# A change to a kernel

A Trainium2 kernel in raw Bass. Each change is traced through the code before it is run; then its result is given, and at the end why.

## The inputs

From the reference program:

~~~python
D_MODEL = 1024
BATCH = 1
SEQ = 256
DEPTH = 1
CHUNK = 64
POOL_GROUPS = 4
POOL_WINDOWS = (2, 4, 8, 16)
POOL_WIDTH = D_MODEL // 2
POOL_GROUP_DIM = POOL_WIDTH // POOL_GROUPS
SB_HEAD_DIM = 64
SB_HEADS = D_MODEL // 128
SB_WIDTH = SB_HEADS * SB_HEAD_DIM
SB_BLOCK = 128
MEM_LEN = 256
X_HEADS = 4
X_HEAD_DIM = D_MODEL // 16
X_WIDTH = X_HEADS * X_HEAD_DIM
N_BRANCHES = 3
D_FF = -(-8 * D_MODEL // (3 * 256)) * 256
RMS_EPS = 1e-6
IN_WIDTH = POOL_WIDTH + 3 * SB_WIDTH + X_WIDTH + N_BRANCHES * D_MODEL
HEAD_DIM = 64
MOBA_HEADS = 8
MOBA_BLOCK = 256
MOBA_TOPK = 3
DSA_HEADS = 8
DSA_MAX_TOPK = 256
IDX_HEADS = 8
IDX_DIM = 64
N_GROUPS = 4
EXPERTS_PER_GROUP = 8
N_EXPERTS = N_GROUPS * EXPERTS_PER_GROUP
EXPERT_TOPK = 2
EXPERT_FF = 512
DISPATCH_BLOCK = 256
Q_CHUNK = 128
ROPE_THETA = 10000.0
NEG = -1e30
MOBA_WIDTH = MOBA_HEADS * HEAD_DIM
DSA_WIDTH = DSA_HEADS * HEAD_DIM
IDX_SCALE = (IDX_HEADS * IDX_DIM) ** -0.5
IN_COLS = sum(IN_SIZES)
def setup_inputs(seed=0):
    out = dict(first_inputs(seed))
    for name, value in second_inputs(seed + 1).items():
        if name != "x":
            out[name + "_2"] = value
    return out
def setup_inputs(seed=0):
    import zlib
    import numpy as np
    out = dict(_drawn_inputs(seed))
    spreads = {}
    factors = {'pool_scale': 2.792,
     'norm_mem': 6.942,
     'norm_ffn_post': 3.063,
     'g_mix_2': 4.26,
     'g_ffn_2': 4.033,
     'b_group_2': 8.0,
     'b_expert_2': 16.01,
     'g_final_2': 8.093}
    for name, (base, spread) in spreads.items():
        noise = np.random.default_rng([zlib.crc32(name.encode()), seed]).standard_normal(out[name].shape)
        drawn = base * np.exp(spread * noise) if base else spread * noise
        out[name] = __import__('jax').numpy.asarray(drawn.astype(out[name].dtype))
    for name, factor in factors.items():
        out[name] = (out[name] * factor).astype(out[name].dtype)
    return out
~~~

## The kernel

This version passes the check below. Parts that the changes do not touch are left out, as marked.

~~~python
import numpy as np
import concourse.bass as bass
from concourse import mybir
F32 = mybir.dt.float32
F32R = mybir.dt.float32r
I32 = mybir.dt.int32
ACT = mybir.ActivationFunctionType
ALU = mybir.AluOpType
AX = mybir.AxisListType
P = 128
T = 256
TB = T // P
D = 1024
KC = D // P
# ... lines 15 to 18 left out
UNIT = 2048
UC = 256
EPS = 1e-6
NEG = -1e30
TAKEN = -3e38
PAD = -2.5e38
TOPK = T // 4
GROUPS, PER_GROUP = 4, 8
# ... lines 27 to 33 stand in the diff
TABLE = {}
_at = 0
for _name, _n in (("ident", P), ("before", P), ("later", P), ("rotate", P), ("keep", CAUSAL), ("hide", CAUSAL),
                  ("cos", 2 * T), ("sin", 2 * T), ("slot", SLOTS), ("rev", EXPERTS), ("revg", GROUPS), ("steps", 8)):
    TABLE[_name] = (_at, _at + _n)
    _at += _n
TABLE_W = _at
def make_table():
# ... lines 42 to 57 left out
    put("hide", np.where(np.concatenate([j <= i, np.ones((P, P), bool), j <= i], 1), 0.0, NEG))
# ... lines 59 to 64 left out
    put("revg", GROUPS - np.arange(GROUPS)[None, :])
# ... lines 66 to 78 left out
def unit_plan(a):
    units = []
    def add(name, w, c0, kc=KC, cols=UC, k0=0, **more):
        src = w[k0 * P:(k0 + kc) * P, c0:c0 + cols].rearrange("(c p) n -> p c n", p=P)
        units.append(dict(name=name, src=[(0, cols, src)], kc=kc, cols=cols, **more))
    kv, w_in = a["w_mem_kv"][0], a["w_in"][0]
    def add_wide(name, w, c0, p=0, **more):
        for j in range(2):
            add(name, w, c0, kc=KC // 2, cols=2 * UC, k0=KC // 2 * j, form="W", j=j, p=p, **more)
    for name, c0, n, f in (("p", 0, 2, "W"), ("q", 512, 2, "B"), ("k", 1024, 2, "B"), ("v", 1536, 2, "W"),
# ... lines 89 to 92 left out
        for j in range(n):
            add(name, w_in, c0 + UC * j, form=f, j=j)
    add("mk", kv, 0, form="B")
    add("mv", kv, UC, form="A")
# ... lines 97 to 99 left out
    for b, j, n in ((0, 0, 2), (0, 2, 2), (2, 0, 4), (1, 0, 2), (1, 2, 2)):
        w, kc, o0 = branches[b]
        add("merge", a[w][0], UC * j, kc=kc, cols=UC * n, form="M", js=range(j, j + n), b=b, o0=o0)
# ... lines 103 to 105 left out
    def add_down(i):
        src = down[i * UC:(i + 1) * UC, :].rearrange("(c p) n -> p c n", p=P)
        units.append(dict(name="down", src=[(0, D, src)], kc=2, cols=D, form="F", i=i))
    for i in range(FF // UC):
        add("g", up, UC * i, form="B", i=i)
        add("u", up, FF + UC * i, form="B", i=i)
# ... lines 112 to 116 left out
    units.append(dict(name="kiwi", kc=KC, cols=136, form="K",
                      src=[(0, DH, src[:, :, 3584:3584 + DH]), (DH, 136, src[:, :, 3584:3656])]))
    for name, c0, f in (("qi", 3072, "B"), ("kb", 2048, "B"), ("qb", 1536, "B"), ("vb", 2560, "W"),
# ... lines 120 to 123 left out
        for j in range(2):
            add(name, w2, c0 + UC * j, form=f, j=j)
    for p in range(4):
        add_wide("gate2", w2, 3656 + 2 * UC * p, p)
    for b, (w, o0) in enumerate((("w_proj_a_2", 0), ("w_proj_b_2", 4))):
        for j in (0, 2):
            add("merge", a[w][0], UC * j, kc=4, cols=2 * UC, form="M", js=range(j, j + 2), b=b, o0=o0)
# ... lines 131 to 234 left out
def layers_kernel(nc, a, table, windows, out):
# ... lines 236 to 264 left out
    gain_rows = [put(f"gain_row{i}", [P, D], F32) for i in range(2)]
# ... lines 266 to 270 left out
    stat = put("stat", [P, 8, 8], F32)
    sq_part = put("sq_part", [P, TB, 4], F32)
# ... lines 273 to 340 left out
    n3g = nc.alloc_sbuf_tensor_at("n3g", [P, TB, KC, P], F32, offset=tab_at + 4 * TABLE["later"][0])
# ... lines 342 to 360 left out
    pick_g = moe("pick_g", [P, TB, GROUPS])
# ... lines 362 to 366 left out
    one_hot = moe("one_hot", [P, TB, P])
# ... lines 368 to 370 left out
    xg = moe("xg", [P, KC, P])
# ... lines 372 to 374 left out
    ps = nc.alloc_psum_tensor("ps", [P, 8, 512], F32)
# ... lines 376 to 403 left out
    even_w, odd_w = ([even_w3[:, :, :] if s is None else slots(s, b) for s, b in zip(at3, (KC, KC, 4))]
                     for at3 in SLOT_OF)
    fourth_w = [extra_w1[:, :, :], extra_w3[:, :, :], even_w[2]]
    third_w = [t[:, :, :].rearrange("p s (c n) -> p (s c) n", c=b // 2) for t, b in zip(third, (KC, KC, 4))]
    def sem(name):
        return nc.alloc_semaphore(name)
# ... lines 410 to 421 left out
    sq_ready, y_half, sq_half = sem("sq_part_ready"), sem("ffn_y_half"), sem("ffn_sq_half")
# ... lines 423 to 432 left out
    sum_hi, n3_ready = sem("merge_hi"), sem("n3_ready")
    piece_done, piece_out = sem("merge_piece_done"), sem("merge_piece_out")
    two_sum, pool_sum, dve_sum = sem("two_branch_sum"), sem("pool_merge_sum"), sem("dve_merge_sum")
    hg_ready, route_T, route_out = sem("hg_ready"), sem("route_T"), sem("route_out")
    vec_T = sem("vec_T")
    sq_done, mean_done, root_done, norm_T = (sem(n) for n in ("sq_done", "mean_done", "rstd_done", "norm_T"))
    pool_w, pool_mixed, pool_p, pool_out = (sem(n) for n in ("pool_w", "pool_mixed", "pool_p", "pool_out"))
    z_done, prep_done, exp_done, mid_ready, mid_done, expo_ready, a_done, right_ready, o_done, pair_out = (
        sem(n) for n in ("z_done", "prep_done", "exp_done", "mid_ready", "mid_done", "expo_ready", "a_done",
                         "right_ready", "o_done", "pair_out"))
# ... lines 443 to 451 left out
    landed_w = [[sem(f"{parity}_w{n}") for n in (1, 3, 2)] for parity in ("even", "odd")]
    first_half = [sem(f"first_half_w{n}") for n in (1, 3, 2)]
    in_fourth = [sem(f"fourth_w{n}_in") for n in (1, 3, 2)]
    in_third3 = [sem(f"third_w{n}_in") for n in (1, 3, 2)]
    route_in, route_exp = sem("route_in"), sem("route_exp")
# ... lines 457 to 463 stand in the diff
    seeded, logit_part = sem("residual_seeded"), sem("logit_part")
    sq_low, gain_high, sq_all = sem("final_sq_low"), sem("final_gain_high"), sem("final_sq_all")
    comb_done = sem("comb_done")
    fin_gain, fin_out = sem("final_gain"), sem("final_out")
    fin_ready = [sem("final_ready0"), sem("final_ready1")]
# ... lines 469 to 473 left out
    def wait_out(eng, u, half=1):
# ... lines 475 to 504 left out
    norm_event, post_event, moe_event, last_event = (0, 1, 3, 5), (2, 4), 6, 7
    out0, out20 = first["out"], first["out2"]
    mean_turn = {event: n + 1 for n, event in enumerate((0, 1, 3, 5, 6, 7))}
# ... lines 508 to 522 left out
    def _(sp):
        def load(u):
            if u >= 3:
                sp.wait_ge(lo_ready, u - 2)
            kc, cols = units[u]["kc"], units[u]["cols"]
            dst = ring[:, u % 3, 0:kc * cols].rearrange("p (c n) -> p c n", c=kc)
            for c0, c1, src in units[u]["src"]:
                sp.dma_start(dst[:, :, c0:c1], src).then_inc(landed[u % 3], 16)
        for tb in range(TB):
            sp.dma_start(h[:, tb, :], a["x"][0, P * tb:P * tb + P, :]).then_inc(in_x[tb], 16)
        for u in range(2):
            dst = ring[:, u, :].rearrange("p (c n) -> p c n", c=KC // 2)
            for half, landing in enumerate((half_in[u], landed[u])):
                part = slice(2 * half, 2 * half + 2)
                sp.dma_start(dst[:, part, :], units[u]["src"][0][2][:, part, :]).then_inc(landing, 16)
# ... lines 538 to 544 left out
        with sp.Fori(2, NF - 1) as i:
            addresses = [sp.snap(i * UC), sp.snap(i * UC + FF), sp.snap(i * 2 - 2)]
            freed = [sp.snap(i * 3 + (S2 - 3 + j - 2)) for j in range(3)]
            for j in range(3):
                s = (S2 + j) % 3
                sp.wait_ge(lo_ready, freed[j])
                if j < 2:
                    dst = ring[:, s, :].rearrange("p (c n) -> p c n", c=KC)
                    src = up_v[:, :, bass.ds(addresses[j], UC)]
                else:
                    dst = ring[:, s, :].rearrange("p (c n) -> p c n", c=2)
                    src = down_v[:, bass.ds(addresses[j], 2), :]
                sp.dma_start(dst, src).then_inc(landed[s], 16)
        w1, w3, w2 = a["w1_2"][0], a["w3_2"][0], a["w2_2"][0]
        sources = (w1.rearrange("e (p c) f -> p e c f", c=KC), w3.rearrange("e (p c) f -> p e c f", c=KC),
                   w2.rearrange("e (p c) n -> p e c n", c=4))
# ... lines 561 to 571 stand in the diff
                half_load(0, 0)
            elif u == second_merge + 2:
                half_load(0, 1)
            elif u == second_merge + 3:
                sp.wait_ge(unit_done, second_merge)
                half_load(1, 0)
            elif u == out20:
                half_load(1, 1)
            load(u)
            if u in (out20, out20 + 1):
                if u == out20:
                    sp.wait_ge(o_done, 28)
                half_load(2, u - out20)
        sp.wait_ge(unit_done, out20)
        expert_load(3, fourth_w, 0, in_fourth[0])
        sp.wait_ge(sum_T, 8)
        expert_load(1, odd_w, 0, landed_w[1][0])
        sp.wait_ge(lo_ready, U - 2)
        expert_load(1, odd_w, 1, landed_w[1][1])
        sp.wait_ge(unit_done, U - 2)
        expert_load(2, third_w, 0, in_third3[0])
        sp.wait_ge(lo_ready, U)
        expert_load(1, odd_w, 2, landed_w[1][2])
        sp.wait_ge(unit_done, U - 1)
        expert_load(2, third_w, 1, in_third3[1])
        sp.wait_ge(unit_done, U)
        expert_load(2, third_w, 2, in_third3[2])
        sp.wait_ge(route_T, 4)
        sp.wait_ge(sq_ready, 4)
# ... lines 601 to 608 stand in the diff
        expert_load(3, fourth_w, 2, in_fourth[2])
        for which in range(3):
            sp.wait_ge((e_w1, e_up, e_y)[which], 2)
            expert_load(5, odd_w, which, landed_w[1][which])
        sp.wait_ge(e_w1, 3)
        expert_load(6, third_w, 0, in_third3[0])
        sp.wait_ge(e_y, 4)
        expert_load(4, even_w, 2, landed_w[0][2])
        for which in (1, 2):
            expert_load(6, third_w, which, in_third3[which])
        for which in range(3):
            sp.wait_ge((e_w1, e_up, e_y)[which], 6)
            expert_load(7, odd_w, which, landed_w[1][which])
        def stream(pass_, lo_pair):
            with sp.Fori(lo_pair, EXPERTS // 2) as i:
                for odd in range(2):
                    e = sp.snap(i * 2 + odd)
                    used = sp.snap(i * 2 + (pass_ * EXPERTS + odd - 1))
                    for which in range(3):
                        sp.wait_ge((e_w1, e_up, e_y)[which], used)
                        expert_load(e, (even_w, odd_w)[odd], which, landed_w[odd][which])
# ... lines 630 to 636 left out
        for tb in range(TB):
# ... lines 638 to 641 left out
    def _(pool):
        nc.gpsimd.memset(minus_half[:, :], -0.5).then_inc(half_ready, 1)
        pool.wait_ge(half_ready, 1)
        def row_load(i, v):
            pool.dma_start(gain_rows[i][:, :], v.partition_broadcast(P)).then_inc(in_gain[i], 16)
        def inverse_root(n):
            pool.wait_ge(mean_done, mean_turn[n])
            nc.gpsimd.tensor_tensor(stat[:, n, 6:8], stat[:, n, 2:4], minus_half[:, :], ALU.pow)\
                .then_inc(root_done, 1)
        def inverse_root_by_block(n):
            event = post_event[n]
            for tb in range(TB):
                pool.wait_ge(post_mean, TB * n + tb + 1)
                nc.gpsimd.tensor_tensor(stat[:, event, 6 + tb:7 + tb], stat[:, event, 2 + tb:3 + tb],
# ... lines 656 to 663 left out
        def add_branch(g, b, j, ended, m):
            total = g[:, 2 * j:2 * j + 2, :].rearrange("p a b -> p (a b)")
            part = g[:, 8 * b + 2 * j:8 * b + 2 * j + 2, :].rearrange("p a b -> p (a b)")
            pool.wait_ge(piece_out, m + 1)
            nc.gpsimd.tensor_tensor(total, total, part, ALU.add).then_inc(ended, 1)
# ... lines 669 to 677 left out
        for c0, n, w, b in ((0, GROUPS, "w_group_2", "b_group_2"), (GROUPS, EXPERTS, "w_expert_2", "b_expert_2")):
# ... lines 679 to 695 left out
    def _(pe):
        mm = nc.tensor.matmul
        def three(dst, l_hi, l_lo, r_hi, r_lo, start, stop):
            mm(dst, l_hi, r_hi, start=start, stop=False)
            mm(dst, l_hi, r_lo, start=False, stop=False)
            return mm(dst, l_lo, r_hi, start=False, stop=stop)
        def unit(u):
            x = units[u]
            kc, cols, s = x["kc"], x["cols"], u % 3
            hi = w_hi[:, s, 0:kc * cols].rearrange("p (c n) -> p c n", c=kc)
            lo = w_lo[:, s, 0:kc * cols].rearrange("p (c n) -> p c n", c=kc)
# ... lines 707 to 779 left out
        def dense(x, bank, hi, lo, part_ready=None):
            kc, cols = x["kc"], x["cols"]
# ... lines 782 to 838 left out
        def row(n):
            pe.wait_ge(root_done, mean_turn[norm_event[n]])
# ... lines 841 to 941 left out
        for step, *arg in plan:
# ... lines 943 to 974 left out
            elif step == "pool_window":
# ... lines 976 to 978 left out
                for g in range(4):
                    dst = ps[:, 6, T * g:T * g + T] if g < 2 else ps[:, 7, T * (g - 2):T * (g - 2) + T]
                    col = slice(P * g, P * g + P)
                    mm(dst, p_tok[:, 0, col], win[:, g, 0:T], start=True, stop=False)
                    last = mm(dst[:, P:T], p_tok[:, 1, col], win[:, g, T:CAUSAL], start=False, stop=True)
                last.then_inc(pool_w, 1)
            elif step == "pool_mix":
# ... lines 986 to 988 left out
                for g in range(4):
                    dst = ps[:, 6, T * g:T * g + T] if g < 2 else ps[:, 7, T * (g - 2):T * (g - 2) + T]
                    last = mm(dst, pool_w_sb[:, g, :], mixed[:, g, :], start=True, stop=True)
# ... lines 992 to 1016 left out
            elif step == "rope":
# ... lines 1018 to 1022 left out
                mm(ps[:, 7, 0:n], const("rotate"), prob_b[r % 2][:, 0:n], start=True, stop=True)\
                    .then_inc(rot_done, 1)
            elif step == "index":
                pe.wait_ge(rope_done, 3)
                for i in (arg[0], arg[0] + 1):
# ... lines 1028 to 1031 left out
                    mm(ps[:, bank, 0:P], q[:, 0:P], kk[:, 0:P], start=True, stop=True)
                    mm(ps[:, bank, P:CAUSAL], q[:, P:T], kk, start=True, stop=True).then_inc(ix_z, 1)
# ... lines 1034 to 1046 left out
        keep_warm(CHOICE_WARM, 5)
        pe.wait_ge(route_sel, 1)
        mm(ps[:, 4, 0:2 * EXPERTS], const("before"), chosen[:, :, :].rearrange("p b e -> p (b e)"), start=True,
           stop=False)
        mm(ps[:, 4, EXPERTS:2 * EXPERTS], ones[:, :], chosen[:, 0, :], start=False, stop=True).then_inc(rank_done, 1)
        mm(ps[:, 7, 0:EXPERTS], ones[:, :], chosen[:, 0, :], start=True, stop=False)
        mm(ps[:, 7, 0:EXPERTS], ones[:, :], chosen[:, 1, :], start=False, stop=True).then_inc(count_done, 1)
        def quad_body(q):
            looped = not isinstance(q, int)
# ... lines 1056 to 1067 stand in the diff
                if looped:
                    arrived = pe.snap(q * 32 + 8 * (e - 2 + e % 2)) if e % 2 == 0 else pe.snap(q * 32 + 8 * (e - 1))
                    return (even_w, odd_w)[e % 2], landed_w[e % 2], arrived
                if q == 0:
                    return ((even_w, odd_w, third_w, fourth_w)[e],
                            (landed_w[0], landed_w[1], in_third3, in_fourth)[e], 16)
                return ((even_w, odd_w, third_w, odd_w)[e],
                        (landed_w[0], landed_w[1], in_third3, landed_w[1])[e], (32, 32, 32, 48)[e])
            def spread_gates():
                pe.wait_ge(hot_ready, q + 1)
                for e in range(QUAD):
                    for tb in range(TB):
                        at_e = T * (e % 2) + P * tb
                        for g in range(4):
                            last = mm(ps[SLOTS * g:SLOTS * g + SLOTS, 4 + e // 2, at_e:at_e + P],
# ... lines 1083 to 1085 left out
            def add_to_tokens(e):
                if e == 0:
                    pe.wait_ge(gt_ready, q + 1)
                    pe.wait_ge(gt_rest, q + 1)
                    if not looped and q == 0:
                        pe.wait_ge(seeded, 4)
                pe.wait_ge(e_yA, pe.snap(e0 + (e + 1)) if looped else e0 + e + 1)
                for tb in range(TB):
                    for g in range(4):
                        part = slice(SLOTS * g, SLOTS * g + SLOTS)
                        last = mm(ps[:, g, T * tb:T * tb + T], gate_T[part, e, P * tb:P * tb + P],
                                  y_part[part, e % 2, :], start=False, stop=True, tile_position=(SLOTS * g, 0),
                                  skip_group_check=True)
                last.then_inc(comb_done, 1)
            for e in range(QUAD):
# ... lines 1101 to 1108 stand in the diff
                            pe.wait_ge((xg_part, xg_ready)[c // 4], q + 1)
                        for g in range(4):
# ... lines 1111 to 1116 stand in the diff
                else:
                    add_to_tokens(e - 1)
                if not looped and q == 0 and e == 0:
                    pe.wait_ge(first_half[2], 16)
                pe.wait_ge(landing[2], arrived)
                pe.wait_ge(e_hidT, done + 1)
                for b in range(4):
                    for g in range(4):
                        last = mm(ps[SLOTS * g:SLOTS * g + SLOTS, 7, 0:UC],
# ... lines 1126 to 1136 left out
    def _(act):
        chain = [0]
        fn = nc.scalar.activation
        def link(ins):
            chain[0] += 1
            ins.then_inc(act_chain, 1)
            act.wait_ge(act_chain, chain[0])
# ... lines 1144 to 1157 left out
        def split_one(u):
            x = units[u]
            n = x["kc"] * x["cols"]
# ... lines 1161 to 1173 left out
        def evacuate(u):
# ... lines 1175 to 1177 left out
            if name in tokens or name in ("gate", "gate2"):
# ... lines 1179 to 1181 left out
                act.wait_ge(root_done, mean_turn[event])
                for tb in range(TB):
# ... lines 1184 to 1186 left out
                    fn(dst, ps[:, banks_of[u][tb], :], ACT.Copy,
                       scale=stat[:, event, 6 + tb:7 + tb]).then_inc(tok_out, 1)
# ... lines 1189 to 1206 left out
        def squares(event, src, ready, junk=junk):
            for tb in range(TB):
                ready(tb)
                ins = fn(junk[:, :], src[:, tb, :], ACT.Square, accum_out=stat[:, event, tb:tb + 1])
# ... lines 1211 to 1216 left out
        def split_half(u, half):
            part = slice(UNIT // 2 * half, UNIT // 2 * half + UNIT // 2)
            act.wait_ge((half_in[u], landed[u])[half], 16)
            fn(w_hi[:, u, part], ring[:, u, part], ACT.Copy).then_inc((hi_half, hi_ready)[half], 1)
# ... lines 1221 to 1255 left out
        for step, *arg in plan:
# ... lines 1257 to 1273 left out
            elif step == "residual":
# ... lines 1275 to 1277 left out
                else:
                    for k in range(2 * TB):
# ... lines 1280 to 1284 left out
                        fn(junk[:, 0:512], ps[:, 4 + k, :], ACT.Square, accum_out=sq_part[:, tb, half:half + 1])\
# ... lines 1286 to 1296 left out
            elif step == "unit":
# ... lines 1298 to 1302 left out
                if units[u]["name"] == "out":
                    half = units[u]["p"]
                    for tb in range(TB if units[u]["j"] else 0):
                        act.wait_ge(*((unit_done, u + 1) if tb else (tok_half, wide_pair[u] + 1)))
                        fn(junk[:, 0:512], ps[:, banks_of[u][tb], :], ACT.Square, accum_out=sq_part[:, tb, half:half + 1])\
                            .then_inc(sq_tok[tb], 1)
                        act.wait_ge(sq_tok[tb], half + 1)
                elif units[u]["name"] == "out2":
                    half = units[u]["p"]
                    for tb in range(TB if units[u]["j"] else 0):
                        part = h[:, tb, 512 * half:512 * half + 512]
                        wait_out(act, u, tb)
                        fn(gain_rows[1][:, 0:512], part, ACT.Square, accum_out=sq_part[:, tb, half:half + 1])\
                            .then_inc(sq_ready, 1)
                        act.wait_ge(sq_ready, 2 * half + tb + 1)
# ... lines 1318 to 1324 left out
            elif step == "sigmoid":
                wait_out(act, (first["merge"], second_merge)[arg[0]] - 1)
                g = (gates, gates2)[arg[0]]
                for b, j in arg[1]:
                    part = g[:, 8 * b + 2 * j:8 * b + 2 * j + 2, :].rearrange("p a b -> p (a b)")
                    fn(part, part, ACT.Sigmoid).then_inc(sig_ready, 1)
# ... lines 1331 to 1352 left out
            elif step == "ffn":
# ... lines 1354 to 1370 left out
                    if j == 0:
                        gate(0, G0 + 1)
                    else:
                        take_low(low_u, 2, G0 + 2, up_low)
                ffn_loop(act, triple)
                split(S2 + 3 * (NF - 1) + 2)
                used = G0 + 3 * NF
        act.wait_ge(root_done, mean_turn[moe_event])
        for tb in range(TB):
            fn(n3g[:, tb, :, :], n3g[:, tb, :, :], ACT.Copy, scale=stat[:, moe_event, 6 + tb:7 + tb])\
                .then_inc(n3_ready, 1)
        act.wait_ge(route_in, 1)
        fn(exp_out[:, :, :].rearrange("p a b -> p (a b)"), exp_in[:, :, :].rearrange("p a b -> p (a b)"), ACT.Exp)\
            .then_inc(route_exp, 1)
        def quad_body(q):
            e0 = act.snap(q * QUAD) if not isinstance(q, int) else 0
            act.wait_ge(xg_half, q + 1)
            fn(xg[:, 0:4, :].rearrange("p a b -> p (a b)"), ps[:, 4, :], ACT.Copy).then_inc(xg_part, 1)
# ... lines 1389 to 1402 left out
        for i in range(2):
            if i:
                act.wait_ge(gain_high, 1)
            for tb in range(TB):
                ins = fn(y_quad[:, 512 * i:512 * i + 512].rearrange("p (a b) -> p a b", a=2),
                         ps[:, 2 * i:2 * i + 2, T * tb:T * tb + T], ACT.Square, accum_out=sq_part[:, tb, i:i + 1])
                link(ins) if tb == 0 else ins.then_inc((sq_low, sq_all)[i], 1)
        act.wait_ge(root_done, mean_turn[last_event])
        act.wait_ge(fin_gain, 1)
        fn(n3[:, 0, :], n3[:, 0, :], ACT.Copy, scale=stat[:, last_event, 6:7]).then_inc(fin_ready[0], 1)
    @block.vector
    def _(dve):
        chain = [0]
        v = nc.vector
        def link(ins):
            chain[0] += 1
            ins.then_inc(dve_chain, 1)
            dve.wait_ge(dve_chain, chain[0])
# ... lines 1421 to 1425 left out
        def split_one(u):
            n = units[u]["kc"] * units[u]["cols"]
            dve.wait_ge(hi_ready, u + 1)
            v.tensor_tensor(w_lo[:, u % 3, 0:n], ring[:, u % 3, 0:n], w_hi[:, u % 3, 0:n].bitcast(F32),
                            ALU.subtract).then_inc(lo_ready, 1)
        def split_ffn(i, j):
# ... lines 1432 to 1436 left out
            v.tensor_tensor(w_lo[:, s, :], ring[:, s, :], w_hi[:, s, :].bitcast(F32), ALU.subtract)\
# ... lines 1438 to 1440 left out
        def mean_square(event):
            v.tensor_scalar(stat[:, event, 2:4], stat[:, event, 0:2], 1.0 / D, EPS, ALU.mult, ALU.add)\
                .then_inc(mean_done, 1)
        def gather_squares(event, n):
            link(v.tensor_reduce(stat[:, event, 0:2], sq_part[:, :, 0:n], AX.X, ALU.add))
            mean_square(event)
            dve.wait_ge(root_done, mean_turn[event])
# ... lines 1448 to 1458 left out
        def first_low(g):
            dve.wait_ge(xh_ready, g + 1)
            for c in (2 * g, 2 * g + 1):
                ins = v.scalar_tensor_tensor(x_lo[:, c, :], ps[:, 2 + g, T * (c % 2):T * (c % 2) + T], vec[:, c:c + 1],
                                             x_hi[:, c, :].bitcast(F32), ALU.mult, ALU.subtract)
            ins.then_inc(x_ready, 1)
        def split_half(u, half):
            part = slice(UNIT // 2 * half, UNIT // 2 * half + UNIT // 2)
            dve.wait_ge((hi_half, hi_ready)[half], u + 1)
            v.tensor_tensor(w_lo[:, u, part], ring[:, u, part], w_hi[:, u, part].bitcast(F32), ALU.subtract)\
# ... lines 1469 to 1476 left out
        def memory_lo(g):
            dve.wait_ge(xh_ready, 4 + g + 1)
            part = slice(2 * g, 2 * g + 2)
            v.tensor_tensor(flat(o_lo[:, part, :]), flat(x_f[:, part, :]), flat(o_hi[:, part, :]).bitcast(F32),
                            ALU.subtract).then_inc(x_ready, 1)
# ... lines 1482 to 1489 left out
        def add_block(n, tb, *gs):
            dve.wait_ge(post_root, TB * n + tb + 1)
            for g in gs:
                cols = slice(UC * g, UC * g + UC)
                v.scalar_tensor_tensor(h[:, tb, cols], y_tok[:, tb, cols], stat[:, post_event[n], 6 + tb:7 + tb],
                                       h[:, tb, cols], ALU.mult, ALU.add).then_inc(h_tok[tb], 1)
# ... lines 1496 to 1503 left out
        def post(n):
# ... lines 1505 to 1509 left out
            else:
                def gained(k):
                    tb, half = divmod(k, 2)
                    cols = slice(512 * half, 512 * half + 512)
# ... lines 1514 to 1553 left out
        def take_middle(k):
            m = ps[:, (6, 2)[k % 2], :]
            dve.wait_ge(mid_done, k + 1)
            if kind(k) == "sb":
                v.tensor_tensor(expo_b[k % 2][:, 0:CAUSAL], expo_b[k % 2][:, 0:CAUSAL], m[:, 0:CAUSAL],
                                ALU.subtract).then_inc(expo_ready, 1)
# ... lines 1560 to 1562 left out
        def take_pair(k):
            if k % 2:
# ... lines 1565 to 1567 left out
                v.tensor_tensor(o_lo[:, c, :], o, o_hi[:, c, :].bitcast(F32), ALU.subtract).then_inc(pair_out, 1)
        def weights(k):
# ... lines 1570 to 1576 left out
            else:
                cut = (0, T, 2 * T) if kd == "x" else (0, P, CAUSAL)
                link(v.reciprocal(softmax[:, 8 * s + 6:8 * s + 8], softmax[:, 8 * s + 2:8 * s + 4]))
                for tb in range(TB):
                    part = prob_b[s][:, cut[tb]:cut[tb + 1]]
# ... lines 1582 to 1588 left out
        def piece(m):
# ... lines 1590 to 1592 left out
            part, total = (flat(g[:, n + 2 * j:n + 2 * j + 2, :]) for n in (8 * b, 0))
            piece_ended(dve, m)
            v.tensor_tensor(part, part, ps[:, m % 2, :], ALU.mult).then_inc(piece_out, 1)
            if b == 1 and j >= 2:
# ... lines 1597 to 1599 left out
                v.tensor_tensor(total, total, part, ALU.add).then_inc(dve_sum, 1)
# ... lines 1601 to 1607 left out
        def rope(r, u):
# ... lines 1609 to 1615 left out
            v.tensor_tensor(dst, expo_b[s][:, 0:n], right_b[s][:, 0:n], ALU.add).then_inc(rope_done, 1)
        def ffn():
            def gate(i, done):
# ... lines 1619 to 1622 left out
                v.tensor_tensor(halves(silu_g[:, :]), ps[:, 0:2, 0:T], halves(low_g[:, :]), ALU.add).then_inc(gate_read, 1)
                dve.wait_ge(gate_read, i + 1)
                v.tensor_tensor(halves(silu_g[:, :]), halves(silu_g[:, :]), row_twice, ALU.mult).then_inc(gate_out, 1)
            def up(i, done):
                dve.wait_ge(unit_done, done)
                dve.wait_ge(up_low, i + 1)
                v.tensor_tensor(halves(act_f[:, :]), ps[:, 2:4, 0:T], halves(low_u[:, :]), ALU.add).then_inc(up_read, 1)
# ... lines 1630 to 1635 left out
            def parts(i):
# ... lines 1637 to 1640 left out
                v.tensor_tensor(lo, act_f[:, :], hi.bitcast(F32), ALU.subtract).then_inc(act_ready, 1)
# ... lines 1642 to 1671 left out
        for step, *arg in plan:
            if step == "norm" and arg[0] == 0:
# ... lines 1674 to 1684 left out
                mean_square(norm_event[0])
            elif step == "memory":
                g = arg[0]
                if g < 0:
# ... lines 1689 to 1691 left out
                    mean_square(norm_event[1])
# ... lines 1693 to 1701 left out
            elif step == "row":
# ... lines 1703 to 1706 left out
                for tb in range(TB):
                    link(v.tensor_scalar(index_w[:, tb, :], ps[:, 3, 8 * tb:8 * tb + 8],
                                         stat[:, norm_event[3], 6 + tb:7 + tb], None, ALU.mult))
# ... lines 1710 to 1713 left out
            elif step == "unit":
# ... lines 1715 to 1727 left out
                if units[u]["name"] == "out" and units[u]["j"]:
# ... lines 1729 to 1731 left out
                    cols = slice(512 * half, 512 * half + 512)
                    for tb in range(TB):
# ... lines 1734 to 1736 left out
                        v.tensor_tensor(y_tok[:, tb, cols], ps[:, banks_of[u][tb], :], gain_rows[0][:, cols], ALU.mult)\
# ... lines 1738 to 1741 left out
                elif units[u]["name"] == "out2" and units[u]["j"]:
                    half = units[u]["p"]
                    if half == 0:
                        dve.wait_ge(in_gain[0], 32)
                    cols = slice(512 * half, 512 * half + 512)
                    for tb in range(TB):
                        dve.wait_ge(*((unit_done, u + 1) if tb else (tok_half, wide_pair[u] + 1)))
# ... lines 1749 to 1760 stand in the diff
            elif step == "pool_mix":
                dve.wait_ge(in_table, 16)
                dve.wait_ge(pool_p, 1)
                for g in range(4):
                    src = ps[:, 6 + g // 2, T * (g % 2):T * (g % 2) + T]
                    gain = vec[:, 16 + g:17 + g]
                    link(v.tensor_scalar(o_hi[:, g, :], src, gain, None, ALU.mult))
                    ins = v.scalar_tensor_tensor(o_lo[:, g, :], src, gain, o_hi[:, g, :].bitcast(F32), ALU.mult,
                                                 ALU.subtract)
                    link(ins) if g < 3 else ins.then_inc(pool_out, 1)
            elif step == "heads":
                if max(sum(arg, [])) < 12:
# ... lines 1773 to 1775 left out
                    for part, ks in ((take_middle, arg[1]), (take_pair, arg[2]), (keep_past, arg[1]),
                                     (weights, arg[0])):
                        for k in ks:
                            part(k)
                else:
                    for part, ks in ((take_pair, arg[2]), (maxima, arg[0]), (weights, arg[0])):
                        for k in ks:
                            part(k)
# ... lines 1784 to 1788 left out
            elif step == "index":
                for i in (arg[0], arg[0] + 1):
                    dve.wait_ge(ix_relu, i + 1)
                    for tb, (c0, c1) in enumerate(columns):
# ... lines 1793 to 1795 left out
                        else:
                            ins = v.scalar_tensor_tensor(score[:, c0:c1], src, w, score[:, c0:c1], ALU.mult, ALU.add)
                        link(ins) if tb == 0 else ins.then_inc(ix_acc, 1)
                    dve.wait_ge(ix_acc, i + 1)
                if arg[0] == 6:
                    link(v.tensor_tensor(work[:, :], score[:, :], const("hide"), ALU.add))
            elif step == "topk":
                for tb, (c0, c1) in enumerate(columns):
                    link(v.max(best8[:, tb, :], work[:, c0:c1]))
                    link(v.match_replace(work[:, c0:c1], best8[:, tb, :], work[:, c0:c1], TAKEN))
            elif step == "select":
                link(v.tensor_scalar(score[:, :], work[:, :], TAKEN / 2, NEG, ALU.is_gt, ALU.mult))
                link(v.tensor_tensor(score[:, :], score[:, :], const("hide"), ALU.add))
        dve.wait_ge(hg_ready, 4)
# ... lines 1810 to 1817 stand in the diff
            link(v.scalar_tensor_tensor(logits[:, tb, :], ps[:, 6 + tb, 0:36], stat[:, moe_event, 6 + tb:7 + tb],
                                        b_route[:, :], ALU.mult, ALU.add))
        def wide(x, n):
            return x.unsqueeze(2).to_broadcast([P, TB, n])
        def tt(dst, a_, b_, op):
            link(v.tensor_tensor(dst, a_, b_, op))
        gmax, place, gsum, _, _, total, share = (r_s[:, i, :] for i in range(7))
        lg, le = logits[:, :, 0:GROUPS], logits[:, :, GROUPS:36]
        link(v.tensor_reduce(gmax, lg, AX.X, ALU.max))
# ... lines 1827 to 1838 stand in the diff
        for tb in range(TB):
            link(v.match_replace(left_e[:, tb, :], top2[:, tb, :], masked_e[:, tb, :], TAKEN))
        v.tensor_scalar(chosen[:, :, :], left_e[:, :, 0:EXPERTS], TAKEN / 2 + PAD / 2, None, ALU.is_lt)\
            .then_inc(route_sel, 1)
        dve.wait_ge(route_sel, 1)
        tt(exp_in[:, :, 0:GROUPS], lg, wide(gmax, GROUPS), ALU.subtract)
        v.tensor_tensor(exp_in[:, :, GROUPS:36], real, wide(best8[:, :, 0], EXPERTS), ALU.subtract)\
            .then_inc(route_in, 1)
        dve.wait_ge(rank_done, 1)
        link(v.scalar_tensor_tensor(flat(rank[:, :, :]), ps[:, 4, 0:2 * EXPERTS], 1.0, flat(chosen[:, :, :]), ALU.add,
                                    ALU.mult))
        def gate_weights():
            dve.wait_ge(route_exp, 1)
            link(v.tensor_reduce(gsum, exp_out[:, :, 0:GROUPS], AX.X, ALU.add))
            link(v.reciprocal(gsum, gsum))
            link(v.tensor_reduce(total, exp_out[:, :, GROUPS:36], AX.X, ALU.add))
            link(v.reciprocal(total, total))
            tt(gate_e[:, :, :], exp_out[:, :, GROUPS:36], wide(total, EXPERTS), ALU.mult)
            tt(gate_e[:, :, :], gate_e[:, :, :], chosen[:, :, :], ALU.mult)
            link(v.tensor_reduce(share, gate_e[:, :, :], AX.X, ALU.add))
            link(v.reciprocal(share, share))
            tt(share, share, gsum, ALU.mult)
            tt(gate_e[:, :, :], gate_e[:, :, :], wide(share, EXPERTS), ALU.mult)
        def count_passes():
            dve.wait_ge(count_done, 1)
            link(v.tensor_reduce(r_s[:, 8, 0:1], ps[:, 7, 0:EXPERTS], AX.X, ALU.max))
            link(v.tensor_scalar(exp_in[:, 0, 0:8], const("steps"), r_s[:, 8, 0:1], None, ALU.is_lt))
            link(v.tensor_reduce(r_s[:, 8, 1:2], exp_in[:, 0, 0:8], AX.X, ALU.add))
            v.tensor_copy(passes_i[:, :], r_s[:, 8, 1:2]).then_inc(passes_ready, 1)
            dve.wait_ge(passes_ready, 1)
        def quad_body(q, i, again=None):
            looped = not isinstance(q, int)
            e0 = dve.snap(q * QUAD) if looped else 0
            at_e = dve.snap(i * QUAD) if looped else i * QUAD
# ... lines 1873 to 1875 left out
            for tb in range(TB):
                mine = rank[:, tb, bass.ds(at_e, QUAD)].unsqueeze(2).to_broadcast([P, QUAD, SLOTS])
                hot = one_hot[:, tb, :].rearrange("p (e s) -> p e s", e=QUAD)
                v.tensor_tensor(hot, slots, mine, ALU.is_equal).then_inc(hot_part, 1)
                dve.wait_ge(hot_part, q * 2 + (tb + 1))
            if not looped:
# ... lines 1882 to 1884 left out
            for tb in range(TB):
                hot = one_hot[:, tb, :].rearrange("p (e s) -> p e s", e=QUAD)
# ... lines 1887 to 1889 left out
            if looped:
# ... lines 1891 to 1894 left out
            for e in range(QUAD):
                done = dve.snap(e0 + (e + 1)) if looped else e + 1
# ... lines 1897 to 1910 left out
        with dve.If(n_pass > 1):
            with dve.Fori(1, n_pass) as again:
                v.tensor_scalar(slot_no[:, :], slot_no[:, :], float(SLOTS), None, ALU.add).then_inc(slot_moved, 1)
# ... lines 1914 to 1918 left out
        for i in (1, 0):
            if i == 0:
                dve.wait_ge(sq_low, 1)
            cols = slice(512 * i, 512 * i + 512)
            for tb in range(TB):
                ins = v.tensor_tensor(n3[:, tb, cols].rearrange("p (a b) -> p a b", a=2),
                                      ps[:, 2 * i:2 * i + 2, T * tb:T * tb + T],
                                      gain_rows[1][:, cols].rearrange("p (a b) -> p a b", a=2), ALU.mult)
# ... lines 1927 to 1929 left out
        link(v.tensor_reduce(stat[:, last_event, 0:2], sq_part[:, :, 0:2], AX.X, ALU.add))
        mean_square(last_event)
        dve.wait_ge(root_done, mean_turn[last_event])
        v.tensor_scalar(n3[:, 1, :], n3[:, 1, :], stat[:, last_event, 7:8], None, ALU.mult).then_inc(fin_ready[1], 1)
# ... lines 1934 to 1954 left out
~~~

## The check

Each version is built for the chip and then run in the instruction-level simulator with its race detector on. The run must end, and the outputs must be finite and agree with the reference within bounds. A version can fail by a data race, a semaphore race, a deadlock, NaN or inf, wrong values, a read of memory that it has not written, or a refusal by the build. The simulator fills memory that was never written with NaN and refuses most reads of bytes that still belong to an earlier tile.

## Change 1, to the kernel above

~~~diff
--- before.py
+++ after.py
@@ -27,7 +27,7 @@
 EXPERTS = GROUPS * PER_GROUP
 EFF = 512
 SLOTS = 32
-CHOICE_WARM = 15
+CHOICE_WARM = 10
 QUAD = 4
 WINDOWS = (2, 4, 8, 16)
 CAUSAL = P + T
@@ -457,7 +457,7 @@
     xg_part, hot_part, slot_moved = sem("xg_part"), sem("hot_part"), sem("slot_moved")
     hot_ready, xg_done, xg_ready, gt_done, gt_ready = (sem(n) for n in ("hot_ready", "xg_done", "xg_ready",
                                                                         "gt_done", "gt_ready"))
-    e_w1 = sem("e_w1")
+    e_w1, e_w1_half = sem("e_w1"), sem("e_w1_half")
     e_up, e_silu, e_hid, e_hidT, e_y, e_yA = (sem(n) for n in (
         "e_up", "e_silu", "e_hid", "e_hidT", "e_y", "e_y_act"))
     gt_rest, xg_half = sem("gt_rest"), sem("xg_half")
@@ -561,11 +561,11 @@
         def expert_load(e, places, which, landing):
             src = sources[which][:, bass.ds(e, 1), :, :].rearrange("p e c n -> p (e c) n")
             sp.dma_start(places[which], src).then_inc(landing, 16)
-        def half_load(which, half):
+        def half_load(which, half, e=0):
             n = (KC, KC, 4)[which] // 2
             part = slice(n * half, n * half + n)
             landing = (first_half, landed_w[0])[half][which]
-            sp.dma_start(even_w[which][:, part, :], sources[which][:, 0, part, :]).then_inc(landing, 16)
+            sp.dma_start(even_w[which][:, part, :], sources[which][:, e, part, :]).then_inc(landing, 16)
         for u in range(S2 + 3 * (NF - 2), U):
             if u == second_merge + 1:
                 sp.wait_ge(o_done, 20)
@@ -601,8 +601,9 @@
         sp.wait_ge(seeded, 4)
         sp.wait_ge(hg_ready, 4)
         expert_load(3, fourth_w, 1, in_fourth[1])
-        sp.wait_ge(e_w1, 1)
-        expert_load(4, even_w, 0, landed_w[0][0])
+        for half in range(2):
+            sp.wait_ge((e_w1_half, e_w1)[half], 1)
+            half_load(0, half, 4)
         sp.wait_ge(e_up, 1)
         expert_load(4, even_w, 1, landed_w[0][1])
         sp.wait_ge(e_y, 1)
@@ -1056,12 +1057,14 @@
             e0 = pe.snap(q * QUAD) if looped else q * QUAD
             if not looped:
                 pe.wait_ge(n3_ready, 2)
-            pe.wait_ge(hot_part, q * 2 + 2)
-            for c in range(KC):
+            for half in range(2):
                 for tb in range(TB):
-                    last = mm(ps[:, 4 + c // 4, P * (c % 4):P * (c % 4) + P], n3g[:, tb, c, :],
-                              one_hot[:, tb, :], start=tb == 0, stop=tb == 1)
-                if c == KC // 2 - 1:
+                    if half == 0:
+                        pe.wait_ge(hot_part, q * 2 + (tb + 1))
+                    for i in range(4):
+                        last = mm(ps[:, 4 + half, P * i:P * i + P], n3g[:, tb, 4 * half + i, :], one_hot[:, tb, :],
+                                  start=tb == 0 and i == 0, stop=tb == 1 and i == 3)
+                if half == 0:
                     last.then_inc(xg_half, 1)
             last.then_inc(xg_done, 1)
             def place_of(e):
@@ -1101,8 +1104,8 @@
                 places, landing, arrived = place_of(e)
                 done = pe.snap(e0 + e) if looped else e0 + e
                 for n in range(2):
-                    if not looped and q == 0 and e == 0:
-                        pe.wait_ge(first_half[n], 16)
+                    if not looped and e == 0 and (q == 0 or n == 0):
+                        pe.wait_ge(first_half[n], 16 * (q + 1))
                     pe.wait_ge(landing[n], arrived)
                     for c in range(KC):
                         if e == 0 and n == 0 and c % 4 == 0:
@@ -1111,6 +1114,8 @@
                             last = mm(ps[SLOTS * g:SLOTS * g + SLOTS, 6, P * n:P * n + P],
                                       xg[:, c, SLOTS * e:SLOTS * e + SLOTS], places[n][:, c, P * g:P * g + P],
                                       start=c == 0, stop=c == KC - 1, tile_position=(0, SLOTS * g))
+                        if not looped and q == 0 and e == 0 and n == 0 and c == KC // 2 - 1:
+                            last.then_inc(e_w1_half, 1)
                     last.then_inc((e_w1, e_up)[n], 1)
                 if e == 0:
                     spread_gates()
@@ -1749,12 +1754,20 @@
                         part = h[:, tb, cols]
                         v.tensor_tensor(part, part, ps[:, banks_of[u][tb], :], ALU.add).then_inc(tok_out, 1)
                         wait_out(dve, u, tb)
-                        v.tensor_tensor(n3g[:, tb, :, 64 * half:64 * half + 64].rearrange("t c p -> t p c"),
-                                        part.rearrange("t (p c) -> t p c", c=KC),
-                                        gain_rows[0][:, cols].rearrange("t (p c) -> t p c", c=KC), ALU.mult)\
-                            .then_inc(hg_ready, 1)
+                        def gathered():
+                            v.tensor_tensor(n3g[:, tb, :, 64 * half:64 * half + 64].rearrange("t c p -> t p c"),
+                                            part.rearrange("t (p c) -> t p c", c=KC),
+                                            gain_rows[0][:, cols].rearrange("t (p c) -> t p c", c=KC), ALU.mult)\
+                                .then_inc(hg_ready, 1)
+                        if not half or not tb:
+                            gathered()
                         if half:
                             take_turned(2 + tb)
+                        if half and tb:
+                            dve.wait_ge(sq_ready, 4)
+                            link(v.tensor_reduce(stat[:, moe_event, 0:2], sq_part[:, :, 0:2], AX.X, ALU.add))
+                            mean_square(moe_event)
+                            gathered()
                 elif u == out20 + 2:
                     take_turned(0)
                     take_turned(1)
@@ -1810,8 +1823,7 @@
         v.memset(masked_e[:, :, EXPERTS:], PAD)
         v.memset(top2[:, :, :], PAD)
         link(v.tensor_scalar(slot_no[:, :], const("slot"), 1.0, None, ALU.add))
-        dve.wait_ge(sq_ready, 4)
-        gather_squares(moe_event, 2)
+        dve.wait_ge(root_done, mean_turn[moe_event])
         dve.wait_ge(logit_done, 1)
         dve.wait_ge(in_route, 64)
         for tb in range(TB):
@@ -1827,12 +1839,11 @@
         tt(pick_g[:, :, :], lg, wide(gmax, GROUPS), ALU.is_equal)
         tt(pick_g[:, :, :], pick_g[:, :, :], const("revg").unsqueeze(1).to_broadcast([P, TB, GROUPS]), ALU.mult)
         link(v.tensor_reduce(place, pick_g[:, :, :], AX.X, ALU.max))
-        tt(pick_g[:, :, :], pick_g[:, :, :], wide(place, GROUPS), ALU.is_equal)
-        link(v.tensor_scalar(pick_g[:, :, :], pick_g[:, :, :], 1.0, -NEG, ALU.subtract, ALU.mult))
+        tt(pick_g[:, :, :], pick_g[:, :, :], wide(place, GROUPS), ALU.is_lt)
         own = pick_g[:, :, :].unsqueeze(3).to_broadcast([P, TB, GROUPS, PER_GROUP])
         real = masked_e[:, :, 0:EXPERTS]
-        tt(real.rearrange("p b (g e) -> p b g e", g=GROUPS), le.rearrange("p b (g e) -> p b g e", g=GROUPS), own,
-           ALU.add)
+        link(v.scalar_tensor_tensor(real.rearrange("p b (g e) -> p b g e", g=GROUPS), own, NEG,
+                                    le.rearrange("p b (g e) -> p b g e", g=GROUPS), ALU.mult, ALU.add))
         for tb in range(TB):
             link(v.max(best8[:, tb, :], masked_e[:, tb, 0:EXPERTS]))
         link(v.tensor_copy(top2[:, :, 0:2], best8[:, :, 0:2]))
~~~

### Trace

1. The hunks, in order.
   - CHOICE_WARM goes from 15 to 10 (warming matmuls on bank 5).
   - A new semaphore `e_w1_half` is added.
   - `half_load` gains an expert index `e`.
   - SP loads expert 4's w1 as two halves, landing on `first_half[0]` and `landed_w[0][0]`.
   - The PE gather goes half by half and tb by tb, with new start/stop flags in banks 4 and 5.
   - The PE waits on `first_half` change, and an `e_w1_half` increment is added.
   - DVE step out2: the last write of `n3g` moves after `take_turned(3)`, a wait on `sq_ready`, the reduce and `mean_square(moe_event)`.
   - The router drops `gather_squares` and keeps the root wait.
   - The group mask becomes `is_lt` followed by one `scalar_tensor_tensor`.

2. Warm count. `keep_warm(CHOICE_WARM, 5)` precedes `wait_ge(route_sel, 1)` on PE. Fewer warming matmuls remove no wait that is printed. The body of `keep_warm` is left out.

3. Half loads. With KC = 8, n = 4, so the parts are 0:4 and 4:8 of `even_w[0]`. The source `sources[0][:, 4, part, :]` has the same [P, 4, 512] shape as the destination.
   - Half 0 waits for `e_w1_half >= 1`. That increment sits on g = 3 of c = 3 for e = 0, n = 0. The Trainium skill's TensorE page says MATMULs complete in program order, so all reads of chunks 0 to 3 are finished.
   - Half 1 waits for `e_w1 >= 1`, which sits on c = 7. Both overwrites are ordered.

4. Landing counts.
   - First trip, q = 0: `first_half[0]` needs 16 and `landed_w[0][0]` needs 16, as before.
   - q = 1, n = 0: `first_half[0]` needs 32 and `landed_w[0][0]` needs 32, so both halves are covered. For n = 1 only `landed_w[0][1]` at 32 is needed, and that load is still whole.
   - Looped q = 2, e = 0: the formula gives 64 - 16 = 48 on `landed_w[0][0]`, the third increment of 16. The half load still adds 16 there, so the sum is unchanged.
   - Could two DMAs in flight share a semaphore? PE has passed both 16s before its first matmul, and SP issues the new ones after that matmul. They cannot.

5. Gather flags. In bank 4, tb = 0, i = 0 has start=True, which clears the whole bank's bits and writes columns 0:128. Then i = 1, 2, 3 find clear bits and overwrite, and tb = 1 accumulates all four. For column groups open at once in the same bank and quadrants, one clear by the first matmul only, with disjoint columns, works, so this is right. Bank 5 repeats it. Would a builder check object to start=False on columns that the opener did not name? No printed line settles that, so it is no basis for a fault.

6. Gather waits. For tb = 0 PE waits on `hot_part >= 2q + 1`, for tb = 1 on 2q + 2. DVE increments once per block. Bank 4 held the rank product, which DVE reads under a `link` before the first hot write. In later quads PE has already waited for `gt_ready` and `gt_rest` at q, which follow the gate reads of banks 4 and 5. `xg_half` sits on tb = 1, i = 3 of bank 4, after all of that bank's writes. Sound.

7. Group mask. Before the last test `pick_g` is reversed rank or 0, and `place` is the maximum. `is_lt` gives 0 for the chosen group and 1 for the others. Then own * -1e30 + le leaves the chosen logits unchanged and puts the others near -1e30, as the old `ADD` did. Operands are SBUF fp32 with the same three free dimensions as before. Values hold.

8. Out2 on DVE, half = 1, tb = 1. New order: h part written, `take_turned(3)`, `wait_ge(sq_ready, 4)`, reduce, `mean_square`, then `gathered()` with `hg_ready` 4. Does `take_turned(3)` need `hg_ready` 4? Its body is left out. SP guards one load with `route_T`, `sq_ready`, `seeded` and `hg_ready` separately, which suggests that the transposes read `h`, not `n3g`. No cycle is shown. ACT's fourth square needs `wait_out(act, u, 1)`, whose increment DVE has already made, so `sq_ready` can reach 4.

9. Who uses the root? Pool's `inverse_root` waits only on `mean_done` and increments `root_done`. ACT then runs `act.wait_ge(root_done, mean_turn[moe_event])` and scales `n3g[:, tb, :, :]` in place, tb = 0 then 1. What orders that after the last `gathered()` write of `n3g[:, 1, :, 64:128]`?

10. In the old code DVE passed `dve.wait_ge(hg_ready, 4)` and only then `gather_squares(moe_event, 2)`, so `mean_done`, `root_done` and ACT's read all followed the complete `n3g`. Now `mean_done` is incremented before that write is issued. DVE's own `wait_ge(hg_ready, 4)` still stands, but nothing after it feeds ACT's scale. tb = 0 is covered: its write (`hg_ready` 3) comes earlier on DVE, before the linked reduce. tb = 1 is not: the chain is DVE mean, Pool pow, ACT scale, beside DVE `gathered()`.

11. Could another ACT wait close it? ACT's printed square steps wait on `tok_out` events, which precede the write. SP's and PE's waits do not reach ACT before its scale: `n3_ready` is produced by it. Some ACT plan lines are left out; a wait on `hg_ready` there would close the gap, but none is printed. If the overlap happens, ACT may also scale the old bytes and DVE then store unscaled ones. Timing alone may hide it, since ACT does tb = 0 first, but no order holds.

12. The router's remaining `wait_ge(root_done, mean_turn[moe_event])` covers DVE's read of `stat`. `sq_part` is complete at `sq_ready` 4. Those are fine.

13. Weighing: the half loads, the gather and the mask trace clean. The unordered pair is DVE's last write of `n3g[:, 1, :, 64:128]` and ACT's in-place scale of `n3g[:, 1]`. The forecast is a data race there; the remaining doubt is the left-out ACT lines.

Verdict before the run: it fails with a data race (chance of passing: 24 in 100).

### Result

The version failed with a data race.

~~~text
RaceCondition: Single-core race (core 0)
READ(n3g_119) without proper synchronization with prior op WRITE(n3g_119) which is DVE instruction #621, but this READ is only synchronized with DVE instructions through #620.
Prior Instruction I-6936 : DVE TensorTensor out=[dt.float32@n3g_119_set+1088:[[2048, 128], [1, 64], [128, 8]]] in=[dt.float32@h_54_set+1536:[[2048, 128], [1, 512]], dt.float32@gain_row0_55_set+512:[[1024, 128], [1, 512]]] op=AluOpType.mult  update:S[hg_ready]++1
Current Instruction I-5733 : ACT Activation out=[dt.float32@n3g_119_set+1024:[[2048, 128], [1, 1024]]] in=[dt.float32@n3g_119_set+1024:[[2048, 128], [1, 1024]], 0, dt.float32@stat_60_set+55:[[64, 128], [1, 1]], 0] func=ActivationFunctionType.Copy  update:S[n3_ready]++1
~~~

## Trying a fix

Steps 9 and 10 found this: I-6936 is the DVE write (#621) of `n3g[:, 1, :, 64:128]`, and I-5733 is ACT's scale of `n3g[:, 1]`, ordered only through #620. ACT needs its own wait for `hg_ready` 4; delaying `mean_square` would undo the overlap.

~~~diff
--- before.py
+++ after.py
@@ -1382,4 +1382,5 @@
                 used = G0 + 3 * NF
         act.wait_ge(root_done, mean_turn[moe_event])
+        act.wait_ge(hg_ready, 4)
         for tb in range(TB):
             fn(n3g[:, tb, :, :], n3g[:, tb, :, :], ACT.Copy, scale=stat[:, moe_event, 6 + tb:7 + tb])\
~~~

The four `hg_ready` increments sit on the four `n3g` writes, so the wait orders ACT's reads and in-place writes after all of them. DVE's last write needs nothing that ACT produces after the wait, so no cycle appears. What remains is what the race hid: the gather's start flags in banks 4 and 5, the half loads and the new mask. They trace clean, though a check of accumulation groups could still object. Chance of passing: 80 in 100.

The patched version passed the check.

The pass confirms that the wait for `hg_ready` 4 cures the race, and that no other fault shows in this check; the patched version was not run on a chip. The patch adds a little more order than needed: ACT's tb 0 scale also waits for the last tb 1 write, though the third increment is enough for it. That gives up the overlap of the two. A wait for `3 + tb` inside the loop would keep it. The gather, half loads and mask passed only together with the rest.

## Why change 1 failed

A consumer reached through an early signal is ordered only behind what its producer had finished by that signal. The Trainium skill's architecture page states that engines run in parallel and that unsynchronised access to the same memory is a hazard. Before the change, `dve.wait_ge(hg_ready, 4)` stood before `gather_squares(moe_event, 2)` and protected these lines. On a chip, ACT could scale old bytes or DVE could store unscaled ones.

The trace in hindsight. The forecast was right, and steps 9 and 10 decided it. Step 11 contains a false statement: it says "ACT's printed square steps wait on `tok_out` events". The printed squares for `out` wait on `unit_done` or `tok_half`, and those for `out2` call `wait_out`, whose body is left out. The finding does not depend on it. Step 8's reading that the transposes use `h` was a guess over a left-out body. Step 11's doubt about an unseen ACT wait on `hg_ready` is settled by the message: no such wait covered the write. The patched version's pass also shows that the build and the simulator accept step 5's start flags.

To carry over. When a signal such as a mean is raised earlier on an engine, list the writes that used to precede it and check that each consumer reached through that signal is still ordered after those of them whose bytes it reads or overwrites; a wait kept on the producing engine after the signal does not protect the consumer.
